# A change to a kernel

A Trainium2 kernel in raw Bass. Each change is traced through the code before it is run; then its result is given, and at the end why.

## The inputs

From the reference program:

~~~python
D_MODEL = 1024
BATCH = 1
SEQ = 256
DEPTH = 1
DEC_BATCH = 8
DEC_SEQ = 8
PAST_LEN = 2048
PAGE_SIZE = 128
D_MIX = D_MODEL
D_CONV = D_MIX // 2
D_HGRN = D_MIX - D_CONV
CONV_WIDTH = 3
CONV_GROUPS = 8
HGRN_EXPAND = 128
HGRN_HEADS = D_HGRN // HGRN_EXPAND
DK = HGRN_EXPAND
DV = D_HGRN // HGRN_HEADS
CHUNK = 64
N_EXPERTS = 32
TOP_K = 4
D_FF = D_MODEL
SWIGLU_LIMIT = 7.0
SWIGLU_ALPHA = 1.702
EPS = 1e-6
D_PROJ = 3 * D_CONV + 4 * D_HGRN
kernel_name = "hybrid_shortconv_hgrn2_moe_step"
_drawn_inputs = setup_inputs
def setup_inputs(seed: int = 0) -> dict:
    key = jax.random.key(seed)
    ks = jax.random.split(key, 24)
    nrm = lambda k, s, sc: jax.random.normal(k, s, jnp.float32) * sc
    return {
        "x_prompt": nrm(ks[0], (BATCH, SEQ, D_MODEL), 1.0),
        "x_sample": nrm(ks[1], (DEC_BATCH, DEC_SEQ, D_MODEL), 1.0),
        "state_conv": nrm(ks[2], (DEPTH, DEC_BATCH, CONV_WIDTH - 1, D_CONV), 1.0),
        "state_hgrn": nrm(ks[3], (DEPTH, DEC_BATCH, HGRN_HEADS, DK, DV), 0.3),
        "lb_logits": nrm(ks[4], (DEPTH + 1, D_HGRN), 0.5),
        "norm_mix_w": 1.0 + nrm(ks[5], (DEPTH, D_MODEL), 0.02),
        "w_in": nrm(ks[6], (DEPTH, D_MODEL, D_PROJ), D_MODEL ** -0.5),
        "conv_w": nrm(ks[7], (DEPTH, CONV_WIDTH, D_CONV), CONV_WIDTH ** -0.5),
        "conv_b": nrm(ks[8], (DEPTH, D_CONV), 0.01),
        "gnorm_w": 1.0 + nrm(ks[9], (DEPTH, D_HGRN), 0.02),
        "w_out": nrm(ks[10], (DEPTH, D_MIX, D_MODEL), D_MIX ** -0.5),
        "norm_ffn_w": 1.0 + nrm(ks[11], (DEPTH, D_MODEL), 0.02),
        "router_w": nrm(ks[12], (DEPTH, D_MODEL, N_EXPERTS), D_MODEL ** -0.5),
        "router_b": nrm(ks[13], (DEPTH, N_EXPERTS), 0.01),
        "w_gate": nrm(ks[14], (DEPTH, N_EXPERTS, D_MODEL, D_FF), D_MODEL ** -0.5),
        "b_gate": nrm(ks[15], (DEPTH, N_EXPERTS, D_FF), 0.01),
        "w_up": nrm(ks[16], (DEPTH, N_EXPERTS, D_MODEL, D_FF), D_MODEL ** -0.5),
        "b_up": nrm(ks[17], (DEPTH, N_EXPERTS, D_FF), 0.01),
        "w_down": nrm(ks[18], (DEPTH, N_EXPERTS, D_FF, D_MODEL), D_FF ** -0.5),
        "b_down": nrm(ks[19], (DEPTH, N_EXPERTS, D_MODEL), 0.01),
        "final_norm_w": 1.0 + nrm(ks[20], (D_MODEL,), 0.02),
    }
def setup_inputs(seed=0):
    import zlib
    import numpy as np
    out = dict(_drawn_inputs(seed))
    spreads = {}
    factors = {'b_gate': 8.0, 'b_up': 22.028, 'b_down': 8.0, 'final_norm_w': 8.622}
    for name, (base, spread) in spreads.items():
        noise = np.random.default_rng([zlib.crc32(name.encode()), seed]).standard_normal(out[name].shape)
        drawn = base * np.exp(spread * noise) if base else spread * noise
        out[name] = __import__('jax').numpy.asarray(drawn.astype(out[name].dtype))
    for name, factor in factors.items():
        out[name] = (out[name] * factor).astype(out[name].dtype)
    return out
~~~

## The kernel

This version passes the check below. Parts that the changes do not touch are left out, as marked.

~~~python
import concourse.bass as bass
from concourse import mybir
from contextlib import ExitStack
def hybrid_shortconv_hgrn2_moe_step(nc, A):
    f32, bf16, u8 = mybir.dt.float32, mybir.dt.bfloat16, mybir.dt.uint8
    i32, u32 = mybir.dt.int32, mybir.dt.uint32
    ALU, ACT, AX = mybir.AluOpType, mybir.ActivationFunctionType, mybir.AxisListType
    D = 1024
    KT = D // 128
    NP, NSEQ, LS = 256, 8, 8
    NT = NP + NSEQ * LS
    TOK = [(0, 128), (128, 128), (256, 64)]
    NH = 4
    E = 32
    SLOTS = 64
    ROUNDS = NT // SLOTS
    HALF = D // 2
    WIDE = [D, D, HALF]
    TOPK = 4
    LIMIT, ALPHA, EPS = 7.0, 1.702, 1e-6
# ... lines 21 to 24 left out
    LPE = 12
    MATS = 3 * E
    GROUP_AT = (8, 12, 0, 4, 16)
    NG_ = len(GROUP_AT)
    SLOTS_IN_RING = 4 * NG_
    FIRST = 2
# ... lines 31 to 41 stand in the diff
        special = (L_S0, L_S0 + 1, L_S0 + NR, L_S0 + NR + 1, L_BIAS, L_BIAS + 1)
        return 16 * sum(1 for q in range(L % NR, L + 1, NR) if q not in special)
# ... lines 44 to 60 left out
    LAST = [0, 6, 3]
# ... lines 62 to 66 left out
    with ctx:
        def sb(name, shape, dt=f32):
            return ctx.enter_context(nc.sbuf_tensor(name, shape, dt))
        def sem(name):
            return ctx.enter_context(nc.semaphore(name))
        ring = sb("ring", [128, SLOTS_IN_RING, 2048])
        x = sb("x", [128, 2 * D + HALF])
        R1 = sb("R1", [128, 5120])
        RT = sb("RT", [128, 2560])
        R4 = sb("R4", [128, 2656])
# ... lines 77 to 79 left out
        def view(region, at, pattern=None, **kw):
            n = 1
            for v in kw.pop("shape"):
                n *= v
            ap = region[:, at:at + n]
            return ap.rearrange(pattern, **kw) if pattern else ap
        xb = [x[:, 0:D], x[:, D:2 * D], x[:, 2 * D:2 * D + HALF]]
# ... lines 87 to 92 left out
        yout = view(R1, 0, "p (b d) -> p b d", shape=(3, D), b=3)
        junk2 = view(R1, 3072, shape=(D,))
# ... lines 95 to 106 left out
        h2f = view(RT, 0, "p (b d) -> p b d", shape=(2, D), b=2)
        kTok = view(R3, 1280, "p (n d) -> p n d", shape=(10, 128), n=10)
        stP = view(RT, 0, "p (h d) -> p h d", shape=(4, 128), h=4)
        tailT = view(RT, 512, shape=(512,))
# ... lines 111 to 125 stand in the diff
        roundStart = consts[:, 546:554]
        seqMask = consts[:, 554:562]
        expId = consts[:, 562:594]
        levMask = sb("levMask", [128, NLEV, 128], u8)
        fold = sb("fold", [128, 64])
        fours = sb("fours", [128, E])
        halfIota = sb("halfIota", [128, 4 * SLOTS])
        levMaskS = sc[:, 3, 384:432].bitcast(u8).rearrange("p (l t) -> p l t", l=3)
# ... lines 134 to 143 stand in the diff
        oml = sb("oml", [128, 4])
        epsT = sb("epsT", [128, 1])
        tail = sb("tail", [128, 4, 18])
        st = sb("st", [128, 24])
# ... lines 148 to 151 left out
        ex = sb("ex", [128, 3, 4])
        comb = sb("comb", [128, 3, E + 1])
        sel = sb("sel", [128, 3, E], bf16)
        posm = sb("posm", [128, 3, E + 1])
# ... lines 156 to 162 stand in the diff
        lateIn = [sem(f"late_in{g}") for g in range(NG_)]
        endIn = sem("end_in")
# ... lines 165 to 167 left out
        s0Out, stOut, tailOut, yOut = sem("s0_out"), sem("state_out"), sem("tail_out"), sem("y_out")
        parMM, histMM, xTMM, projMM, levMM, oMM = sem("par_mm"), sem("hist_mm"), sem("xT_mm"), sem("proj_mm"), sem("lev_mm"), sem("o_mm")
# ... lines 170 to 172 left out
        wUsed = sem("w_used")
        xgMM, gtMM, xgTMM, hidTMM, scatMM = sem("xg_mm"), sem("gt_mm"), sem("xgT_mm"), sem("hidT_mm"), sem("scat_mm")
# ... lines 175 to 180 left out
        sigDone, xgOut, gtOut, hidTOut = sem("sig_done"), sem("xg_out"), sem("gt_out"), sem("hidT_out")
        finSq, finRoot = sem("fin_sq"), sem("fin_root")
# ... lines 183 to 186 left out
                                                         sem("sel_done"), sem("pos_out"))
        h2Parts, roundsDone, histOut, epsOut, maskOut = (sem("h2_parts"), sem("rounds_done"), sem("hist_out"), sem("eps_out"),
# ... lines 189 to 196 stand in the diff
        busyOut = sem("busy_out")
        identIn, foldOut, foldMM, finFoldMM, earlyP = sem("ident_in"), sem("fold_out"), sem("fold_mm"), sem("fin_fold_mm"), sem("early_p")
        rwOut = sem("rw_out")
        lgPartMM, lgPartOut = sem("lg_part_mm"), sem("lg_part_out")
        vSelDone, s0Scaled, tailIn, biasDone, biasPart, biasRest, ehDone = (sem("vsel_done"), sem("s0_scaled"), sem("tail_in"),
# ... lines 202 to 215 left out
        START = 1
        def bank(h):
            return 2 + 2 * (h % 2) + h // 2
        def credit(eng, *sems):
            for s in sems:
# ... lines 221 to 229 stand in the diff
                        one_round(r)
                        close_round(r)
# ... lines 232 to 239 stand in the diff
        def _(sp):
            def load_matrix(i, e, m):
                g = i % NG_
                at = GROUP_AT[g]
                sp.dma_start(ring[:, at:at + 4, :].rearrange("p s n -> p (s n)"), w_exp[m][e]).then_inc(groupIn[g], 16)
                sp.sem_inc(lateIn[g], 16)
            def load_half(i, e, m, half):
                g = i % NG_
                at = GROUP_AT[g] + 2 * half
                sp.dma_start(ring[:, at:at + 2, :].rearrange("p s n -> p (s n)"),
                             w_exp[m][e, :, 4 * D * half:4 * D * half + 4 * D]).then_inc((groupIn, lateIn)[half][g], 16)
# ... lines 251 to 269 left out
            sp.dma_start(rw[:], A["router_w"][0].rearrange("(k p) e -> p k e", p=128)).then_inc(routerIn, 16)
            sp.dma_start(rb[:], A["router_b"][0].partition_broadcast(128)).then_inc(routerIn, 16)
            sp.wait_ge(projMM, load_done(L_BIAS + 1 - NR))
            for m in range(3):
                for part in range(4):
                    sp.dma_start(biasRaw[32 * part:32 * part + 32, D * m:D * m + D], b_exp[m]).then_inc(biasIn, 16)
            for c in range(4):
                sp.wait_ge(projMM, load_done(L_WOUT + c - NR))
                sp.dma_start(slot_k(L_WOUT + c, D), w_out[:, 2 * c:2 * c + 2, :]).then_inc(ringIn[(L_WOUT + c) % NR], 16)
# ... lines 279 to 299 stand in the diff
                    load_half(i, e, m, 0)
                    if i == MATS - 1:
                        sp.wait_ge(wUsed, used(3))
                        load_quarter(i, e, m, 2, lateIn[i % NG_])
                        sp.wait_ge(wUsed, used(4))
                        load_quarter(i, e, m, 3, endIn)
                    else:
                        sp.wait_ge(wUsed, used(4))
                        load_half(i, e, m, 1)
# ... lines 309 to 336 stand in the diff
            sp.wait_ge(tailOut, 32)
        @block.gpsimd
        def _(pool):
# ... lines 340 to 346 left out
            for p in range(2):
                pool.tensor_tensor(vSel[p], v[:, 2, 128 * p:128 * p + 128].unsqueeze(1).broadcast_to([128, 4, 128]),
                                   seqMask[:, 0:4].unsqueeze(2).broadcast_to([128, 4, 128]), ALU.mult).then_inc(vSelDone, 1)
# ... lines 350 to 354 left out
            def pick(value, par):
                pool.sem_inc(aloneP, 1)
                pool.tensor_copy(eh[:, par, :], expCol[:, value].broadcast_to([128, SLOTS])).then_inc(ehDone, 1)
            pool.wait_ge(tailIn, 1)
            def one_round(r):
                pool.wait_ge(ehDone, r * (E + 1) + START)
# ... lines 361 to 371 stand in the diff
            further_rounds(pool, one_round)
        @block.scalar
        def _(act):
            credit(act, sigDone, xgOut, gtOut, hidTOut, yHigh, yMid)
            act.dma_start(parRows[:], A["par_rows"]).then_inc(parIn, 16)
            act.dma_start(histRows[0:16, :], A["state_conv"][0].rearrange("b w c -> (b w) c")).then_inc(histIn, 16)
            act.wait_ge(epsOut, 1)
            act.activation(st[:, 22:23], epsT[:], ACT.Sqrt).then_inc(warm, 1)
            for b in range(3):
# ... lines 381 to 384 left out
                if b < 2:
                    act.wait_ge(ssqDone, b + 1)
                    total = st[:, b:b + 1]
# ... lines 388 to 479 left out
            def bring_table(func, n):
                act.wait_ge(warm, n)
                act.activation(st[:, 22:23], epsT[:], func).then_inc(warm, 1)
# ... lines 483 to 499 left out
            act.activation(tailT[0:18, :], ps[0:18, 7, :], ACT.Copy).then_inc(tailTOut, 1)
            act.wait_ge(tailTOut, 1)
            act.dma_start(A["new_conv_prompt"][0, 0], tailT[0:2, :]).then_inc(tailOut, 16)
# ... lines 503 to 559 stand in the diff
            def did(ins, s=step):
                ins.then_inc(s, 1)
                count[s.name] = count.get(s.name, 0) + 1
                return s, count[s.name]
            def need(*done):
# ... lines 565 to 571 stand in the diff
            did(dve.memset(u[:, :, 0:2], 0.0))
            did(dve.memset(comb[:], 0.0))
            did(dve.memset(posm[:], 0.0))
            did(dve.memset(lg[:], 0.0))
            def scale_rows(b):
                dve.wait_ge(rootDone, b + 1)
                need(did(dve.reciprocal(st[:, 6 + b:7 + b], st[:, 3 + b:4 + b])))
                TS(xs[b], xb[b], st[:, 6 + b:7 + b], None, ALU.mult).then_inc(scaleDone, 1)
            LB, CW, CB, GN, NM, NF, NG = 0, 8, 20, 24, 28, 36, 44
            def norm_columns(b):
                t0, n = TOK[b]
# ... lines 583 to 821 left out
            def one_round(r):
                p0, e0 = r * (E + 1), r * E
                def prepare(m, col):
                    dve.wait_ge(xgMM, m + START)
                    dve.wait_ge(gtMM, m + START)
                    for b in range(3):
                        ins = spread(b, col)
                    ins.then_inc(prep, 1)
                def keep_gates(m, col, par):
                    dve.tensor_copy(gates[:, par, :], comb[:, :, col].rearrange("p b o -> p (b o)")).then_inc(gatesDone, 1)
                def gathered(m):
                    dve.wait_ge(xgTMM, m + 1 + START)
                    TT(xgT.rearrange("p (c a s) -> p c a s", c=4, a=2),
# ... lines 835 to 846 stand in the diff
                    dve.wait_ge(yMid, e + START)
                    TT(yrest, ps[:, 2, :], ysb[0], ALU.subtract).then_inc(yRest, 1)
# ... lines 849 to 854 stand in the diff
                else:
                    count_rounds()
                gathered(p0)
                if isinstance(r, int):
                    weigh(0, 3)
                keep_gates(p0, slice(0, 1), buf(0))
                if isinstance(r, int):
# ... lines 862 to 920 stand in the diff
            pe.wait_ge(busyOut, 1)
# ... lines 922 to 928 stand in the diff
                return ins
            for b in range(3):
# ... lines 931 to 934 left out
                if b == 0:
                    pe.wait_ge(ssqDone, 3)
                    pe.wait_ge(foldOut, 1)
                    sum_halves(st[:, 2:3], ps[:, 7, 0:1]).then_inc(foldMM, 1)
# ... lines 939 to 1190 left out
            def one_round(r):
                p0, e0 = r * (E + 1), r * E
                def gather(m):
                    pe.wait_ge(prep, m + 1 + START)
                    pe.wait_ge(xgTOut, m + START)
                    if not isinstance(m, int) or m > 0:
                        gather_block(0)
                        gather_block(1)
                    gather_block(2).then_inc(xgMM, 1)
                def turn_gates(m):
                    pe.wait_ge(roundsDone, 1)
                    pe.wait_ge(prep, m + 1 + START)
                    pe.wait_ge(gtOut, m + START)
                    for b, (t0, n) in enumerate(TOK):
                        ins = MM(ps[:, 5, t0:t0 + n], P[0:n, b, :], identb[0:n, 0:n], start=True, stop=True)
                    ins.then_inc(gtMM, 1)
                def turn(m):
                    pe.wait_ge(xgOut, m + 1 + START)
# ... lines 1209 to 1233 stand in the diff
                    for k in range(KT):
                        if k == 0:
# ... lines 1236 to 1246 stand in the diff
                            if k // 2 < len(between):
                                between[k // 2]()
                def fourth(ap, c):
                    return ap.rearrange("p (q j) -> p j q", j=4)[:, c, :]
                half_c = lambda ap: (lambda k: ap[:, 128 * (k % 4) + 64 * (k // 4):128 * (k % 4) + 64 * (k // 4) + 64])
                gather(p0)
                turn_gates(p0)
                if isinstance(r, int):
                    stay_busy(1)
# ... lines 1256 to 1327 stand in the diff
        ("new_hgrn_sample", (1, 8, 4, 128, 128))]
def _constants():
    import numpy as np
# ... lines 1331 to 1339 left out
    return consts, np.ascontiguousarray(np.stack(lev, axis=1).astype(np.float32))
def kernel(**inputs):
# ... lines 1342 to 1344 left out
    nc = bacc.Bacc("TRN2", target_bir_lowering=False, num_devices=1, dynamic_dma_scratch_size=1024)
# ... lines 1346 to 1353 stand in the diff
    for n, shape in _OUT:
# ... lines 1355 to 1358 left out
~~~

## The check

Each version is built for the chip and then run in the instruction-level simulator with its race detector on. The run must end, and the outputs must be finite and agree with the reference within bounds. A version can fail by a data race, a semaphore race, a deadlock, NaN or inf, wrong values, a read of memory that it has not written, or a refusal by the build. The simulator fills memory that was never written with NaN and refuses most reads of bytes that still belong to an earlier tile.

## Change 1, to the kernel above

~~~diff
--- before.py
+++ after.py
@@ -31,11 +31,17 @@
     PER_LOOP = NG_
     LOOPS = (E - FIRST) // PER_LOOP
     ML = 3 * PER_LOOP
+    I_GATE, I_UP, I_DOWN = [0] + [3 * j - 1 for j in range(1, E)], [1] + [3 * j for j in range(1, E)], [3 * j + 4 for j in range(E - 1)] + [MATS - 1]
+    BEFORE_LOOP = I_GATE[FIRST]
     HALVES_TO, HALVES_FROM = 12, MATS - 12
+    def matrix_of(i):
+        for m, at in enumerate((I_GATE, I_UP, I_DOWN)):
+            if i in at:
+                return at.index(i), m
+    def used_after(at, j):
+        return 4 * (at[j] + 1)
     def buf(j):
-        return (0, 1, 0, 1, 2)[(j - FIRST) % PER_LOOP]
-    def buf_before(j):
-        return buf(j - 1) if j else buf(E - 1)
+        return j % PER_LOOP
     def loads_of(g):
         return len(range(g, MATS, NG_))
     def ring_value(L):
@@ -111,15 +117,19 @@
         x2T = view(R1, 3840, "p (k t) -> p k t", shape=(8, 128), k=8)
         lgPart = view(R1, 4864, shape=(128,))
         ga, gs, gu, xgs, xgT = [view(RT, 512 * n, shape=(512,)) for n in range(5)]
-        hidT, gt, hid, yrest = ga, gs, gu, xgs
+        gt, hid, yrest, yLast = gs, gu, xgs, xgT
+        hidT = view(R1, 3840, shape=(512,))
         ysb = R1[:, 4608:5120].bitcast(bf16).rearrange("p (s d) -> p s d", s=2)
         ysb = [ysb[:, 0, :], ysb[:, 1, :], R4[:, 2400:2656].bitcast(bf16)]
+        gates = view(R4, 1856, "p (n b) -> p n b", shape=(PER_LOOP, 3), n=PER_LOOP)
         cv = view(R4, 0, "p (c t) -> p c t", shape=(4, NT), c=4)
         u = view(R4, 1280, "p (c t) -> p c t", shape=(4, NT + 2 + 2 * NSEQ), c=4)
         junk = view(R4, 0, shape=(D,))
         bias3 = R4[:, 0:1536].bitcast(bf16).rearrange("p (m d) -> p m d", m=3)
         oh = view(R4, 1536, "p (b k e) -> p b k e", shape=(3, TOPK, E), b=3, k=TOPK)
-        PT = R4[:, 1920:2400].bitcast(bf16).rearrange("p (n t) -> p n t", n=3)
+        PT = [R4[:, at:at + NT // 2].bitcast(bf16) for at in (1920, 2080, 2240, 1536, 1696)]
+        fnwAll = ring[:, GROUP_AT[1], :]
+        fnw = [fnwAll[:, 0:D], fnwAll[:, 0:D], fnwAll[:, D:D + HALF]]
         consts = sb("consts", [128, 128 * 4 + 34 + 8 + 8 + 32])
         ident, tri, ones, iota2 = [consts[:, 128 * n:128 * n + 128] for n in range(4)]
         expCol = consts[:, 512:546]
@@ -134,10 +144,9 @@
         trib = sb("trib", [128, 128], bf16)
         onesb = sb("onesb", [128, 128], bf16)
         identb = sb("identb", [128, 128], bf16)
-        gates = sb("gates", [128, 3, 3])
         rw = sb("rw", [128, 8, E])
         rb = sb("rb", [128, E])
-        parRows = sb("parRows", [60, 128])
+        parRows = sb("parRows", [52, 128])
         par = sb("par", [128, 52])
         lbW = sb("lbW", [128, 5, 4])
         lb = sb("lb", [128, 4])
@@ -156,7 +165,8 @@
         cmax = sb("cmax", [128, 1])
         roundsT = sb("rounds", [128, 1], i32)
         P = sb("P", [128, 4, 2 * SLOTS], bf16)
-        eh = sb("eh", [128, 3, SLOTS], bf16)
+        eh = sb("eh", [128, PER_LOOP, SLOTS], bf16)
+        PTLast = sb("PTLast", [128, NT])
         ps = ctx.enter_context(nc.psum_tensor("ps", [128, 8, 512], f32))
         ringIn = [sem(f"ring_in{s}") for s in range(NR)]
         groupIn = [sem(f"group_in{g}") for g in range(NG_)]
@@ -189,8 +199,8 @@
                                                          sem("mask_out"))
         prep, gatesDone, aDone, uDone, tDone = sem("prep"), sem("gates_done"), sem("a_done"), sem("u_done"), sem("t_done")
         hidDone, xgTOut, accDone = sem("hid_done"), sem("xgT_out"), sem("acc_done")
-        posShift, moeDone, finDone, normed = sem("pos_shift"), sem("moe_done"), sem("fin_done"), sem("normed")
-        lastMM, fnwMM = sem("last_mm"), sem("fnw_mm")
+        posShift, finDone, normed = sem("pos_shift"), sem("fin_done"), sem("normed")
+        finScale, fnwIn, ptLastOut = sem("fin_scale"), sem("fnw_in"), sem("pt_last_out")
         yHigh, yRest, yMid, yLow = sem("y_high"), sem("y_rest"), sem("y_mid"), sem("y_low")
         aloneP, aloneV, aloneT = sem("alone_pool"), sem("alone_dve"), sem("alone_pe")
         warm = sem("warm")
@@ -221,9 +231,12 @@
                 eng.sem_inc(s, START)
         def count_of_rounds(eng):
             return eng.value_load(roundsT[0:1, :], min_val=1, max_val=ROUNDS)
-        def further_rounds(eng, one_round, close_round=lambda r: None, rounds=None):
+        def further_rounds(eng, one_round, close_round=lambda r: None, rounds=None, ending=lambda: None):
             rounds = count_of_rounds(eng) if rounds is None else rounds
-            with eng.If(rounds > 1):
+            with eng.If(rounds < 2):
+                ending()
+                eng.nop()
+            with eng.Else():
                 close_round(0)
                 with eng.Fori(1, ROUNDS) as r:
                     with eng.If(rounds > r):
@@ -232,8 +245,7 @@
                         eng.nop()
                     with eng.Else():
                         eng.nop()
-                eng.nop()
-            with eng.Else():
+                ending()
                 eng.nop()
         block = ctx.enter_context(nc.Block())
         @block.sync
@@ -279,21 +291,21 @@
             for i in range(2):
                 for before in range(GROUP_AT[i], GROUP_AT[i] + 4):
                     sp.wait_ge(projMM, load_done(before))
-                load_matrix(i, 0, i)
+                load_matrix(i, *matrix_of(i))
             sp.wait_ge(stSOut, NH)
             sp.dma_start(A["new_hgrn_sample"][0].rearrange("b h k v -> k (b h) v"), s0).then_inc(s0Out, 16)
             sp.wait_ge(mixDone, NH)
             sp.wait_ge(stSMM, 2)
             sp.wait_ge(vSelDone, 2)
-            load_half(4, 1, 1, 0)
+            load_half(4, *matrix_of(4), 0)
             sp.wait_ge(s0Out, 16)
             sp.wait_ge(biasDone, 1)
-            load_matrix(2, 0, 2)
+            load_matrix(2, *matrix_of(2))
             sp.wait_ge(woutMM, 3)
-            load_matrix(3, 1, 0)
-            load_half(4, 1, 1, 1)
+            load_matrix(3, *matrix_of(3))
+            load_half(4, *matrix_of(4), 1)
             for i in range(NG_, MATS):
-                e, m = i // 3, i % 3
+                e, m = matrix_of(i)
                 used = lambda n: 4 * (i - NG_) + n + START
                 if i < HALVES_TO or i >= HALVES_FROM:
                     sp.wait_ge(wUsed, used(2))
@@ -309,28 +321,36 @@
                 else:
                     sp.wait_ge(wUsed, used(4))
                     load_matrix(i, e, m)
-                if i % ML == 3 * FIRST - 1 and 3 * FIRST < i < MATS - 1:
-                    sp.sem_inc(endIn, 16)
             sp.wait_ge(roundsDone, 1)
+            NEXT = MATS - NG_ + 2
             def all_loads(r):
-                for i in range(3 * FIRST):
+                for i in range(BEFORE_LOOP):
                     sp.wait_ge(wUsed, r * (LPE * E) + 4 * max(0, i - NG_ + 1) + START)
-                    load_matrix(i, i // 3, i % 3)
+                    load_matrix(i, *matrix_of(i))
                 with sp.Fori(0, LOOPS) as it:
-                    for n in range(ML):
-                        i = 3 * FIRST + n
+                    for i in range(BEFORE_LOOP, BEFORE_LOOP + ML):
                         sp.wait_ge(wUsed, r * (LPE * E) + it * (4 * ML) + (4 * (i - NG_ + 1) + START))
-                        load_matrix(i, it * PER_LOOP + i // 3, i % 3)
-                    sp.sem_inc(endIn, 16)
-            further_rounds(sp, all_loads)
+                        j, m = matrix_of(i)
+                        load_matrix(i, it * PER_LOOP + j, m)
+                sp.wait_ge(wUsed, r * (LPE * E) + 4 * (MATS - NG_) + START)
+                load_matrix(MATS - 1, E - 1, 2)
+                sp.sem_inc(endIn, 16)
+                sp.wait_ge(wUsed, r * (LPE * E) + 4 * NEXT + START)
             yp = A["y_prompt"][0].rearrange("(b p) d -> b p d", p=128)
             ys = A["y_sample"].rearrange("s t d -> (s t) d")
-            for b in range(2):
-                sp.wait_ge(finDone, b + 1)
-                sp.dma_start(yp[b], yout[:, b, :]).then_inc(yOut, 16)
-            sp.wait_ge(finDone, 3)
-            for half in range(2):
-                sp.dma_start(ys[:, HALF * half:HALF * half + HALF], yout[64 * half:64 * half + 64, 2, 0:HALF]).then_inc(yOut, 16)
+            def outputs():
+                sp.wait_ge(wUsed, 4 * NEXT + START)
+                sp.dma_start(fnw[0], A["final_norm_w"].partition_broadcast(128)).then_inc(fnwIn, 16)
+                for half in range(2):
+                    w = A["final_norm_w"][HALF * half:HALF * half + HALF]
+                    sp.dma_start(fnw[2][64 * half:64 * half + 64], w.partition_broadcast(64)).then_inc(fnwIn, 16)
+                for b in range(2):
+                    sp.wait_ge(finDone, b + 1)
+                    sp.dma_start(yp[b], yout[:, b, :]).then_inc(yOut, 16)
+                sp.wait_ge(finDone, 3)
+                for half in range(2):
+                    sp.dma_start(ys[:, HALF * half:HALF * half + HALF], yout[64 * half:64 * half + 64, 2, 0:HALF]).then_inc(yOut, 16)
+            further_rounds(sp, all_loads, ending=outputs)
             sp.wait_ge(yOut, 64)
             sp.wait_ge(s0Out, 16)
             sp.wait_ge(stOut, 16)
@@ -361,11 +381,10 @@
                 pool.wait_ge(wUsed, r * (LPE * E) + START)
                 pick(slice(0, 1), buf(0))
                 for j in range(FIRST):
-                    pool.wait_ge(wUsed, r * (LPE * E) + LPE * j + START)
                     pick(slice(j + 1, j + 2), buf(j + 1))
                 with pool.Fori(0, LOOPS) as it:
                     for j in range(FIRST, FIRST + PER_LOOP):
-                        pool.wait_ge(wUsed, r * (LPE * E) + (it * (LPE * PER_LOOP) + LPE * j) + START)
+                        pool.wait_ge(wUsed, r * (LPE * E) + (it * (LPE * PER_LOOP) + used_after(I_GATE, j - 1)) + START)
                         pick(bass.ds(it * PER_LOOP + (j + 1), 1), buf(j + 1))
             one_round(0)
             pool.wait_ge(roundsDone, 1)
@@ -503,57 +522,76 @@
             act.dma_start(A["new_conv_sample"][0].rearrange("b w c -> (b w) c"), tailT[2:18, :]).then_inc(tailOut, 16)
             def one_round(r):
                 p0, e0 = r * (E + 1), r * E
-                def keep_rows(m, scattered):
+                def keep_rows(m, split):
                     act.wait_ge(xgMM, m + 1 + START)
                     act.wait_ge(xgTMM, m + START)
-                    act.wait_ge(yLow, scattered + START)
+                    act.wait_ge(yLow, split + START)
                     act.activation(xgs, ps[:, 3, :], ACT.Copy).then_inc(xgOut, 1)
                 def keep_slots(m, scattered, par):
                     act.wait_ge(gtMM, m + 1 + START)
                     act.wait_ge(scatMM, scattered + START)
-                    act.activation(PT[:, par, :], ps[:, 5, 0:NT], ACT.Copy).then_inc(gtOut, 1)
+                    act.activation(PT[par], ps[:, 5, 0:NT], ACT.Copy).then_inc(gtOut, 1)
+                def sigmoid(e):
+                    act.wait_ge(aDone, e + 1 + START)
+                    act.wait_ge(hidDone, e + START)
+                    act.activation(gs, ga, ACT.Sigmoid, scale=ALPHA).then_inc(sigDone, 1)
+                def keep_hidden(e):
+                    act.wait_ge(hidTMM, e + 1 + START)
+                    act.activation(hidT, ps[:, 4, :], ACT.Copy).then_inc(hidTOut, 1)
                 keep_rows(p0, e0)
                 keep_slots(p0, e0 * 3, buf(0))
                 if isinstance(r, int):
                     for b in range(3):
                         exps(b)
                     bring_table(ACT.Sigmoid, 2)
+                sigmoid(e0)
+                keep_rows(p0 + 1, e0)
+                keep_hidden(e0)
+                keep_slots(p0 + 1, e0 * 3, buf(1))
                 def experts(it, these):
                     for j in these:
                         e = e0 + (it * PER_LOOP + j)
                         m = p0 + (it * PER_LOOP + (j + 1))
-                        act.wait_ge(aDone, e + 1 + START)
-                        act.wait_ge(hidDone, e + START)
-                        act.activation(gs, ga, ACT.Sigmoid, scale=ALPHA).then_inc(sigDone, 1)
-                        keep_rows(m, e)
-                        act.wait_ge(hidTMM, e + 1 + START)
-                        act.wait_ge(wUsed, e * LPE + START)
-                        act.activation(hidT, ps[:, 4, :], ACT.Copy).then_inc(hidTOut, 1)
-                        keep_slots(m, e * 3 + 3, buf(j + 1))
-                        act.wait_ge(wUsed, e * LPE + LPE + START)
-                        act.wait_ge(scatMM, e * 3 + 3 + START)
+                        before = e0 + (it * PER_LOOP + (j - 1))
+                        sigmoid(e)
+                        keep_rows(m, before)
+                        keep_slots(m, before * 3, buf(j + 1))
+                        act.wait_ge(wUsed, r * (LPE * E) + it * (LPE * PER_LOOP) + used_after(I_DOWN, j - 1) + START)
+                        act.wait_ge(scatMM, before * 3 + START)
                         act.activation(ysb[0], ps[:, 2, :], ACT.Copy).then_inc(yHigh, 1)
-                        act.wait_ge(yRest, e + 1 + START)
+                        keep_hidden(e)
+                        act.wait_ge(yRest, before + 1 + START)
                         act.activation(ysb[1], yrest, ACT.Copy).then_inc(yMid, 1)
-                experts(0, range(FIRST))
+                experts(0, range(1, FIRST))
                 with act.Fori(0, LOOPS) as it:
                     experts(it, range(FIRST, FIRST + PER_LOOP))
+                act.wait_ge(gtOut, p0 + E + START)
+                act.wait_ge(scatMM, e0 * 3 + START)
+                act.activation(PTLast[:], PT[buf(E - 1)], ACT.Copy).then_inc(ptLastOut, 1)
+                act.wait_ge(wUsed, (r + 1) * (LPE * E) + START)
+                act.wait_ge(xgTOut, p0 + (E + 1) + START)
+                act.activation(yLast[:, 0:256], ps[:, 2, 0:256], ACT.Copy).then_inc(yHigh, 1)
+                act.sem_inc(yMid, 1)
+            def norms():
+                bring_table(ACT.Sqrt, 3)
+                for b in range(3):
+                    act.wait_ge(accDone, 3 * (E - 1) + b + 1 + START)
+                    if b:
+                        act.wait_ge(finSq, b)
+                    act.activation(junk2[:, 0:WIDE[b]], xb[b], ACT.Square, accum_out=st[:, b:b + 1]).then_inc(finSq, 1)
+                    if b < 2:
+                        act.wait_ge(finSq, b + 1)
+                        total = st[:, b:b + 1]
+                    else:
+                        act.wait_ge(finFoldMM, 1)
+                        total = ps[:, 5, 0:1]
+                    act.activation(st[:, 3 + b:4 + b], total, ACT.Sqrt, bias=epsT[:], scale=1.0 / D).then_inc(finRoot, 1)
+            def close_round(r):
+                act.wait_ge(accDone, (r + 1) * (3 * E) + START)
+                act.nop()
             one_round(0)
             act.wait_ge(roundsDone, 1)
-            further_rounds(act, one_round)
-            bring_table(ACT.Sqrt, 3)
-            for b in range(3):
-                act.wait_ge(moeDone, b + 1)
-                if b:
-                    act.wait_ge(finSq, b)
-                act.activation(junk2[:, 0:WIDE[b]], xb[b], ACT.Square, accum_out=st[:, b:b + 1]).then_inc(finSq, 1)
-                if b < 2:
-                    act.wait_ge(finSq, b + 1)
-                    total = st[:, b:b + 1]
-                else:
-                    act.wait_ge(finFoldMM, 1)
-                    total = ps[:, 3, 0:1]
-                act.activation(st[:, 3 + b:4 + b], total, ACT.Sqrt, bias=epsT[:], scale=1.0 / D).then_inc(finRoot, 1)
+            further_rounds(act, one_round, close_round, ending=norms)
         @block.vector
         def _(dve):
             count = {}
@@ -565,7 +603,6 @@
                 for s, n in done:
                     dve.wait_ge(s, n)
             credit(dve, posShift, prep, gatesDone, yRest, yLow, aDone, uDone, tDone, hidDone, xgTOut, accDone)
-            dve.sem_inc(accDone, 3)
             TT, TS, STT = dve.tensor_tensor, dve.tensor_scalar, dve.scalar_tensor_tensor
             did(dve.memset(epsT[:], EPS), epsOut)
             dve.memset(busy, 1.0).then_inc(busyOut, 1)
@@ -835,12 +872,12 @@
                        ps[:, 3, :].rearrange("p (c a s) -> p c a s", c=4, a=2),
                        par[:, NG:NG + 8].rearrange("p (a c) -> p c a", a=2).unsqueeze(3).broadcast_to([128, 4, 2, SLOTS]),
                        ALU.mult).then_inc(xgTOut, 1)
-                def add_rows(m0, e, par):
-                    dve.wait_ge(gatesDone, m0 + START)
+                def add_rows(m0, e, par, banks=(6, 6, 6)):
+                    dve.wait_ge(gatesDone, m0 + 1 + START)
                     for b in range(3):
                         dve.wait_ge(scatMM, e * 3 + (b + 1) + START)
                         dve.wait_ge(accDone, e * 3 + b + START)
-                        rows = ps[:, 6:8, :].rearrange("p a n -> p (a n)") if b < 2 else ps[:, 6, :]
+                        rows = ps[:, banks[b]:banks[b] + 2, :].rearrange("p a n -> p (a n)") if b < 2 else ps[:, banks[b], :]
                         STT(xb[b], rows, gates[:, par, b:b + 1], xb[b], ALU.mult, ALU.add).then_inc(accDone, 1)
                 def split_rows(e):
                     dve.wait_ge(yHigh, e + 1 + START)
@@ -849,6 +886,10 @@
                     dve.wait_ge(yMid, e + 1 + START)
                     dve.wait_ge(yRest, e + 1 + START)
                     TT(ysb[2], yrest, ysb[1], ALU.subtract).then_inc(yLow, 1)
+                if not isinstance(r, int):
+                    dve.wait_ge(prep, p0 + START)
+                    dve.sem_inc(aloneV, 1)
+                    TS(posm[:], posm[:], -float(SLOTS), None, ALU.add).then_inc(posShift, 1)
                 dve.wait_ge(posShift, r + START)
                 if not isinstance(r, int):
                     prepare(p0, slice(0, 1))
@@ -862,59 +903,55 @@
                     dve.wait_ge(tailOut, 32)
                     dve.wait_ge(roundsDone, 1)
                     rounds.append(count_of_rounds(dve))
+                def gate_up(e, m, col, j, used, rows=()):
+                    prepare(m, col)
+                    if rows:
+                        add_rows(*rows)
+                    dve.wait_ge(wUsed, used + used_after(I_GATE, j) + START)
+                    TS(ga, ps[:, 0, :], LIMIT, None, ALU.min).then_inc(aDone, 1)
+                    dve.wait_ge(aDone, e + 1 + START)
+                    dve.wait_ge(sigDone, e + 1 + START)
+                    TT(gt, ga, gs, ALU.mult).then_inc(tDone, 1)
+                    dve.wait_ge(wUsed, used + used_after(I_UP, j) + START)
+                    dve.wait_ge(hidTMM, e + START)
+                    TS(gu, ps[:, 1, :], LIMIT, -LIMIT, ALU.min, ALU.max).then_inc(uDone, 1)
+                    dve.wait_ge(tDone, e + 1 + START)
+                    dve.wait_ge(uDone, e + 1 + START)
+                    STT(hid, gu, 1.0, gt, ALU.add, ALU.mult).then_inc(hidDone, 1)
+                    keep_gates(m, col, buf(j + 1))
+                    gathered(m)
+                gate_up(e0, p0 + 1, slice(1, 2), 0, r * (LPE * E))
                 def experts(it, these):
                     for j in these:
                         e = e0 + (it * PER_LOOP + j)
                         m = p0 + (it * PER_LOOP + (j + 1))
                         col = slice(j + 1, j + 2) if isinstance(it, int) else bass.ds(it * PER_LOOP + (j + 1), 1)
-                        prepare(m, col)
-                        if not isinstance(e, int) or e > 0:
-                            add_rows(p0 + (it * PER_LOOP + j), e, buf_before(j))
-                        dve.wait_ge(wUsed, e * LPE + 4 + START)
-                        TS(ga, ps[:, 0, :], LIMIT, None, ALU.min).then_inc(aDone, 1)
-                        dve.wait_ge(aDone, e + 1 + START)
-                        dve.wait_ge(sigDone, e + 1 + START)
-                        TT(gt, ga, gs, ALU.mult).then_inc(tDone, 1)
-                        dve.wait_ge(wUsed, e * LPE + 8 + START)
-                        dve.wait_ge(hidTMM, e + START)
-                        TS(gu, ps[:, 1, :], LIMIT, -LIMIT, ALU.min, ALU.max).then_inc(uDone, 1)
-                        dve.wait_ge(tDone, e + 1 + START)
-                        dve.wait_ge(uDone, e + 1 + START)
-                        STT(hid, gu, 1.0, gt, ALU.add, ALU.mult).then_inc(hidDone, 1)
-                        dve.wait_ge(accDone, e * 3 + 3 + START)
-                        keep_gates(m, col, buf(j + 1))
-                        gathered(m)
-                        split_rows(e)
-                experts(0, range(FIRST))
+                        rows = (p0 + (it * PER_LOOP + (j - 2)), e0 + (it * PER_LOOP + (j - 2)), buf(j - 2)) if j > 1 else ()
+                        gate_up(e, m, col, j, r * (LPE * E) + it * (LPE * PER_LOOP), rows)
+                        split_rows(e0 + (it * PER_LOOP + (j - 1)))
+                experts(0, range(1, FIRST))
                 with dve.Fori(0, LOOPS) as it:
                     experts(it, range(FIRST, FIRST + PER_LOOP))
-                dve.wait_ge(prep, p0 + (E + 1) + START)
-                dve.sem_inc(aloneV, 1)
-                TS(posm[:], posm[:], -float(SLOTS), None, ALU.add).then_inc(posShift, 1)
-                dve.wait_ge(accDone, (e0 + E) * 3 + START)
-                dve.wait_ge(xgTOut, (r + 1) * (E + 1) + START)
-                dve.sem_inc(aloneV, 1)
+                add_rows(p0 + (E - 2), e0 + (E - 2), buf(E - 2))
+                dve.wait_ge(wUsed, (r + 1) * (LPE * E) + START)
+                dve.wait_ge(xgTOut, p0 + (E + 1) + START)
+                dve.tensor_copy(yLast[:, 256:512], ps[:, 2, 256:512]).then_inc(yLow, 1)
+                dve.sem_inc(yRest, 1)
+                add_rows(p0 + (E - 1), e0 + (E - 1), buf(E - 1), LAST)
             rounds = []
             one_round(0)
-            further_rounds(dve, one_round, rounds=rounds[0])
-            def final_scale(b):
-                fnw = ps[:, 4:6, :].rearrange("p a n -> p (a n)") if b < 2 else ps[:, 2, :]
-                dve.wait_ge(finRoot, b + 1)
-                need(did(dve.reciprocal(st[:, 6 + b:7 + b], st[:, 3 + b:4 + b])))
-                STT(yout[:, b, 0:WIDE[b]], xb[b], st[:, 6 + b:7 + b], fnw, ALU.mult, ALU.mult).then_inc(finDone, 1)
-            for b in range(3):
-                dve.wait_ge(lastMM, b + 1)
-                rows = ps[:, LAST[b]:LAST[b] + 2, :].rearrange("p a n -> p (a n)") if b < 2 else ps[:, LAST[b], :]
-                STT(xb[b], rows, gates[:, buf(E - 1), b:b + 1], xb[b], ALU.mult, ALU.add).then_inc(moeDone, 1)
-            dve.wait_ge(moeDone, 3)
-            dve.wait_ge(fnwMM, 1)
-            for b in range(3):
-                final_scale(b)
+            def scales():
+                dve.wait_ge(fnwIn, 48)
+                for b in range(3):
+                    dve.wait_ge(finRoot, b + 1)
+                    dve.reciprocal(st[:, 6 + b:7 + b], st[:, 3 + b:4 + b]).then_inc(finScale, 1)
+                    dve.wait_ge(finScale, b + 1)
+                    STT(yout[:, b, 0:WIDE[b]], xb[b], st[:, 6 + b:7 + b], fnw[b], ALU.mult, ALU.mult).then_inc(finDone, 1)
+            further_rounds(dve, one_round, rounds=rounds[0], ending=scales)
         @block.tensor
         def _(pe):
             MM, TR = pe.matmul, pe.transpose
             credit(pe, wUsed, xgMM, gtMM, xgTMM, hidTMM, scatMM)
-            pe.sem_inc(scatMM, 3)
             def keep_busy(n):
                 for _ in range(n):
                     MM(ps[:, 1, :], busy[:, 0:128], busy[:, 128:640], start=True, stop=True)
@@ -922,7 +959,7 @@
             keep_busy(8)
             pe.wait_ge(identIn, 16)
             pe.wait_ge(parIn, 16)
-            TR(ps[:, 0, 0:52], parRows[0:52], ident[0:52, 0:52]).then_inc(parMM, 1)
+            TR(ps[:, 0, 0:52], parRows[:], ident[0:52, 0:52]).then_inc(parMM, 1)
             def sum_halves(column, out):
                 for half in range(2):
                     ins = MM(out[64 * half:64 * half + 64], fold[:], column, start=True, stop=True)
@@ -1209,25 +1246,28 @@
                     for c in range(4):
                         ins = TR(ps[:, 3, 128 * c:128 * c + 128], fourth(xgs, c), ident)
                     ins.then_inc(xgTMM, 1)
-                def scatter(b, e, par):
+                def scatter(b, e, m, par):
                     t0, n = TOK[b]
+                    if b == 0:
+                        pe.wait_ge(yLow, e + 1 + START)
+                        pe.wait_ge(yMid, e + 1 + START)
+                        pe.wait_ge(gtOut, m + 1 + START)
                     pe.wait_ge(accDone, e * 3 + b + START)
                     if n == 64:
                         pe.sem_inc(aloneT, 1)
                     for part in range(3):
                         for half in range(2):
                             to = ps[:, 6 + half, :] if b < 2 else ps[64 * half:64 * half + 64, 6, :]
-                            ins = MM(to, PT[64 * half:64 * half + 64, par, t0:t0 + n],
+                            ins = MM(to, PT[par][64 * half:64 * half + 64, t0:t0 + n],
                                      ysb[part][64 * half:64 * half + 64, :], start=(part == 0), stop=(part == 2))
                     ins.then_inc(scatMM, 1)
-                def product(mat, bank, lhs, e, it, j, between=(), operand=None):
+                def product(mat, lhs, i, it, par, between=(), operand=None):
                     shape, cols = (in_fours, half_of) if mat < 2 else (lambda ap: ap, lambda ap, half: ap[:, 512 * half:512 * half + 512])
                     for half in range(2):
-                        MM(shape(ps[64 * half:64 * half + 64, bank, :]), eh[:, buf(j), :], cols(bias3[:, mat, :], half),
+                        MM(shape(ps[64 * half:64 * half + 64, mat, :]), eh[:, par, :], cols(bias3[:, mat, :], half),
                            start=True, stop=False)
                     if operand:
                         pe.wait_ge(*operand)
-                    i = 3 * j + mat
                     g = i % NG_
                     at = GROUP_AT[g]
                     arrived = r * (16 * loads_of(g)) + it * (16 * ML // NG_) + 16 * (i // NG_) + 16
@@ -1236,11 +1276,11 @@
                             pe.wait_ge(groupIn[g], arrived)
                         if k == 4:
                             pe.wait_ge(lateIn[g], arrived)
-                        if k == 6 and i == 3 * (FIRST + PER_LOOP) - 1:
-                            pe.wait_ge(endIn, (r * LOOPS + it) * 16 + 16)
+                        if k == 6 and i == MATS - 1:
+                            pe.wait_ge(endIn, r * 16 + 16)
                         w = ring[:, at + k // 2, D * (k % 2):D * (k % 2) + D]
                         for half in range(2):
-                            ins = MM(shape(ps[64 * half:64 * half + 64, bank, :]), lhs(k), cols(w, half),
+                            ins = MM(shape(ps[64 * half:64 * half + 64, mat, :]), lhs(k), cols(w, half),
                                      start=False, stop=(k == KT - 1))
                         if k % 2:
                             ins.then_inc(wUsed, 1)
@@ -1256,72 +1296,68 @@
                 turn(p0)
                 if isinstance(r, int):
                     stay_busy(3)
+                def gate_up(e, m, j, it, between=()):
+                    pe.wait_ge(ehDone, m + 1 + START)
+                    pe.wait_ge(xgTOut, m + 1 + START)
+                    pe.wait_ge(aDone, e + START)
+                    product(0, half_c(xgT), I_GATE[j], it, buf(j), between)
+                    pe.wait_ge(uDone, e + START)
+                    product(1, half_c(xgT), I_UP[j], it, buf(j))
+                    gather(m + 1)
+                def down(e, j, it, between):
+                    pe.wait_ge(yRest, e + START)
+                    product(2, half_c(hidT), I_DOWN[j], it, buf(j), between, operand=(hidTOut, e + 1 + START))
+                def turn_hidden(e):
+                    pe.wait_ge(hidDone, e + 1 + START)
+                    pe.wait_ge(hidTOut, e + START)
+                    for c in range(4):
+                        ins = TR(ps[:, 4, 128 * c:128 * c + 128], fourth(hid, c), ident)
+                    ins.then_inc(hidTMM, 1)
+                gate_up(e0, p0, 0, 0)
+                turn_hidden(e0)
+                turn_gates(p0 + 1)
+                turn(p0 + 1)
                 def experts(it, these):
                     for j in these:
-                        e = e0 + (it * PER_LOOP + j)
-                        m0 = p0 + (it * PER_LOOP + j)
-                        m = p0 + (it * PER_LOOP + (j + 1))
-                        def scatter_before(b, e=e, m0=m0, j=j):
-                            if b == 0:
-                                pe.wait_ge(yLow, e + START)
-                                pe.wait_ge(yMid, e + START)
-                                pe.wait_ge(gtOut, m0 + START)
-                            scatter(b, e, buf_before(j))
-                        pe.wait_ge(ehDone, m + START)
-                        pe.wait_ge(xgTOut, m + START)
-                        pe.wait_ge(aDone, e + START)
-                        product(0, 0, half_c(xgT), e, it, j, [lambda: None] + [lambda b=b: scatter_before(b) for b in range(3)]
-                                if not isinstance(e, int) or e > 0 else [])
-                        pe.wait_ge(uDone, e + START)
-                        product(1, 1, half_c(xgT), e, it, j)
-                        gather(m)
-                        pe.wait_ge(hidDone, e + 1 + START)
-                        pe.wait_ge(hidTOut, e + START)
-                        for c in range(4):
-                            ins = TR(ps[:, 4, 128 * c:128 * c + 128], fourth(hid, c), ident)
-                        ins.then_inc(hidTMM, 1)
-                        turn_gates(m)
-                        turn(m)
-                        pe.wait_ge(yRest, e + START)
-                        product(2, 2, half_c(hidT), e, it, j, operand=(hidTOut, e + 1 + START))
-                experts(0, range(FIRST))
+                        e, m = e0 + (it * PER_LOOP + j), p0 + (it * PER_LOOP + j)
+                        before = e0 + (it * PER_LOOP + (j - 1))
+                        after = p0 + (it * PER_LOOP + (j + 1))
+                        e2, m2 = e0 + (it * PER_LOOP + (j - 2)), p0 + (it * PER_LOOP + (j - 2))
+                        gate_up(e, m, j, it, [lambda: None] + [lambda b=b: scatter(b, e2, m2, buf(j - 2)) for b in range(3)] if j > 1 else [])
+                        down(before, j - 1, it, [lambda: turn_gates(after), lambda: turn(after)])
+                        turn_hidden(e)
+                experts(0, range(1, FIRST))
                 with pe.Fori(0, LOOPS) as it:
                     experts(it, range(FIRST, FIRST + PER_LOOP))
+                down(e0 + (E - 1), E - 1, 0, [lambda b=b: scatter(b, e0 + (E - 2), p0 + (E - 2), buf(E - 2)) for b in range(3)])
+                pe.wait_ge(ptLastOut, r + 1)
+                pe.wait_ge(yHigh, e0 + E + START)
+                pe.wait_ge(yLow, e0 + E + START)
+                pe.wait_ge(xgTOut, p0 + (E + 1) + START)
+                for b, (t0, n) in enumerate(TOK):
+                    if b == 1:
+                        pe.wait_ge(accDone, (e0 + (E - 1)) * 3 + START)
+                    for half in range(2):
+                        to = ps[:, LAST[b] + half, :] if b < 2 else ps[64 * half:64 * half + 64, LAST[b], :]
+                        ins = MM(to, PTLast[64 * half:64 * half + 64, t0:t0 + n], yLast[64 * half:64 * half + 64, :],
+                                 start=True, stop=True)
+                    ins.then_inc(scatMM, 1)
             def close_round(r):
                 p0, e0 = r * (E + 1), r * E
                 pe.wait_ge(yMid, e0 + E + START)
-                pe.wait_ge(yLow, e0 + E + START)
+                pe.wait_ge(yRest, e0 + E + START)
                 pe.wait_ge(accDone, (e0 + E) * 3 + START)
-                pe.wait_ge(xgTOut, p0 + (E + 1) + START)
                 pe.wait_ge(gtOut, p0 + (E + 1) + START)
                 pe.sem_inc(aloneT, 1)
+            def fold_final():
+                pe.wait_ge(gtOut, (E + 1) + START)
+                pe.wait_ge(finSq, 3)
+                sum_halves(st[:, 2:3], ps[:, 5, 0:1]).then_inc(finFoldMM, 1)
             one_round(0)
             pe.wait_ge(roundsDone, 1)
-            further_rounds(pe, one_round, close_round)
-            pe.wait_ge(accDone, E * 3 + START)
-            pe.wait_ge(xgTOut, (E + 1) + START)
-            pe.wait_ge(gtOut, (E + 1) + START)
-            for part, ready in enumerate((yHigh, yMid, yLow)):
-                pe.wait_ge(ready, E + START)
-                for b, (t0, n) in enumerate(TOK):
-                    for half in range(2):
-                        to = ps[:, LAST[b] + half, :] if b < 2 else ps[64 * half:64 * half + 64, LAST[b], :]
-                        ins = MM(to, PT[64 * half:64 * half + 64, buf(E - 1), t0:t0 + n],
-                                 ysb[part][64 * half:64 * half + 64, :], start=(part == 0), stop=(part == 2))
-                    if part == 2:
-                        ins.then_inc(lastMM, 1)
-            FN = 52
-            for k in range(D // 128):
-                row = ident[0:FN + 8, FN + k:FN + k + 1]
-                at = 128 * (k % 4)
-                MM(ps[:, 4 + k // 4, at:at + 128], row.broadcast_to([FN + 8, 128]), parRows[:], start=True, stop=True)
-                half = slice(64 * (k // 4), 64 * (k // 4) + 64)
-                ins = MM(ps[half, 2, at:at + 128], row.broadcast_to([FN + 8, 64]), parRows[:], start=True, stop=True)
-            ins.then_inc(fnwMM, 1)
-            pe.wait_ge(finSq, 3)
-            sum_halves(st[:, 2:3], ps[:, 3, 0:1]).then_inc(finFoldMM, 1)
+            further_rounds(pe, one_round, close_round, ending=fold_final)
 _IN = ["x_prompt", "x_sample", "state_conv", "state_hgrn", "w_in", "w_out", "router_w", "router_b", "w_gate", "b_gate",
-       "w_up", "b_up", "w_down", "b_down"]
+       "w_up", "b_up", "w_down", "b_down", "final_norm_w"]
 _ROWS = ["lb_logits", "conv_w", "conv_b", "gnorm_w", "norm_mix_w", "norm_ffn_w"]
 _OUT = [("y_prompt", (1, 256, 1024)), ("y_sample", (8, 8, 1024)), ("new_conv_prompt", (1, 1, 2, 512)),
         ("new_hgrn_prompt", (1, 1, 4, 128, 128)), ("new_conv_sample", (1, 8, 2, 512)),
@@ -1346,8 +1382,7 @@
     arrays = {n: np.ascontiguousarray(inputs[n]) for n in _IN}
     arrays["par_rows"] = np.concatenate([np.ascontiguousarray(inputs[n]).reshape(-1, 128) for n in _ROWS])
     fours = np.ascontiguousarray(inputs["norm_ffn_w"]).reshape(128, 2, 4).transpose(1, 2, 0).reshape(8, 128)
-    last = np.ascontiguousarray(inputs["final_norm_w"]).reshape(8, 128)
-    arrays["par_rows"] = np.concatenate([arrays["par_rows"], fours, last])
+    arrays["par_rows"] = np.concatenate([arrays["par_rows"], fours])
     arrays["consts"], arrays["lev_mask"] = _constants()
     aps = {n: nc.dram_tensor("in_" + n, a.shape, mybir.dt.from_np(a.dtype), kind="ExternalInput").ap()
            for n, a in arrays.items()}
~~~

### Trace

1. The hunks, in order.
   - Tables: `I_GATE/I_UP/I_DOWN`, `BEFORE_LOOP`, `matrix_of`, `used_after`, `buf(j) = j % 5`.
   - Views: `hidT` to R1 3840, `gates` to R4 1856, five `PT`, `fnw` in ring slot 12, `yLast = xgT`.
   - Tiles: `parRows` 52 rows, `eh` of 5, new `PTLast`.
   - Semaphores: `finScale`, `fnwIn`, `ptLastOut` in; `moeDone`, `lastMM`, `fnwMM` out.
   - `further_rounds` takes an `ending` in both branches.
   - SP: loads by `matrix_of`, one `endIn`, `outputs`. Pool: `pick` timing.
   - ACT: reordered experts, a `yLast` half, `norms`.
   - DVE: `gate_up`, `add_rows` two experts late, `scales`.
   - PE: `gate_up`, `down`, `turn_hidden`, new last scatter, `fold_final`.
   - Host: `final_norm_w` becomes an input; `par_rows` shrinks.

2. Matrix order. Gates are 0, 2, 5, ..., 92; ups 1, 3, 6, ..., 93; downs 4, 7, ..., 94, then 95. All 96 appear once. PE runs gate0, up0, gate1, up1, down0, then gate j, up j, down j-1 for j=2.., and down31 last, so use order equals index order. In the loop at `it`=5, j=6, the last down is 19+75=94, expert 30. Round-0 `used(n)` waits 4(i-5)+n+1, which is matrix i-5. `arrived` for 95 is 16*19+16=320 and group 0 has 20 loads. `endIn` gets 16 once per round and `r * 16 + 16` is waited once. Closed.

3. Further-round loads: `BEFORE_LOOP`=5, then 5..19 with 15 per trip up to 94, then 95 after 4*91 uses, which is matrix 90. i=7 gives `matrix_of` (1, 2), so expert 5*it+1. Closed.

4. Does `fnw` overwrite live weights? Slot 12 belongs to group 1, whose last matrix is 91, used at count 368. `NEXT`=93 makes SP wait 372+1. The three DMAs give `fnwIn` 48, and `dve.wait_ge(fnwIn, 48)` takes the full total. Each half of `fnw[2]` sits on partitions 64*half, as in `xb[2]`. Closed.

5. `par_rows`: 8+12+4+4+8+8=44 plus 8 is 52, equal to `parRows` and the 52x52 identity. Columns 44 to 51 still serve `NG`.

6. R4 overlap. `oh` is 1536..1920; `PT[3]` 1536..1696, `PT[4]` 1696..1856, `gates` 1856..1871. Is `oh` still read? `keep_gates(p0, ...)` follows `weigh(0, 3)` directly and reads `comb` with no wait of its own. The body of `weigh` is left out, so its final wait is not visible. `PT[3]` is first written for m=3, after a `prep` from a later DVE instruction. No fault shows.

7. R1 overlap. `hidT` 3840..4352 covers part of `x2T` and meets `ysb` (4608) nowhere. `junk2` ends at 4096, but `norms` first waits `accDone` 94+START, which follows the last scatter, hence `down(31)`. Other views of R1 are left out. `yout` is written after that same chain.

8. First trips. PE `gate_up(e0)` ends with `gather(1)`, needing `prep` 2, which DVE issues first in its `gate_up`. `turn_hidden(0)` needs `hidDone`, which needs ACT's `sigmoid`. `turn(1)` needs `keep_rows(1)`, which ACT issues before `keep_hidden(0)`. At j=1, `down(0)` holds `turn_gates(2)` and `turn(2)`; ACT issues `keep_rows(2)`, `keep_slots(2)`, waits `wUsed` 20, copies bank 2, then does `keep_hidden(1)`, whose `hidTMM` follows `down(0)`. No cycle.

9. Middle trip j=2: DVE `prepare(3)`, then `add_rows` for expert 0 waits `scatMM` 1..3, issued by PE inside gate 2. Those scatters wait `yLow` 1, from `split_rows(0)` in the previous DVE trip. `scatter` b=1 waits `accDone` 1, which DVE supplies before waiting for gate 2. Is `hidT` overwritten early? ACT waits for `used_after(I_DOWN, j - 1)` before `keep_hidden(e)`. Is `yrest` (=`xgs`) written before `turn` ends? `gathered(m)` waits `xgTMM` m+1 first. Closed.

10. Credits. Removing three extra counts from `accDone` and `scatMM` matches the new `e*3+b+1`. 32 experts add 96; `norms` waits 94, 95, 96 plus START. The `add_rows` calls cover 0..29 in the loop, then 30 and 31.

11. Rings of five. `gates` for m overwrites m-5, added in trip m-3, before `keep_gates` in trip m-1. `PT` for m=j+1 waits scatters through j-2, and m-5 is older. `eh` for j+1 waits gate j-1 (matrix 3j-4), while its old user's down is 3j-8. Closed.

12. Last expert. ACT copies `PT[1]` to `PTLast` after `gtOut` 32+START; m=32 goes to buffer 2. Then `yLast` is written after `wUsed` 384+START and `xgTOut` 33+START, so matrix 93 no longer reads `xgT` and the m=32 write has landed. PE waits `yHigh`, `yLow` at 32. Banks are 0,1 (`hidDone` 32 observed, after both reads), 6,7 (`accDone` 93), and 3 (`xgTOut` 33). DVE reads `LAST` banks 0:2, 6:8, 3. `PTLast` and `yLast` are both fp32, each output is 512 columns, one bank, and precision does not fall.

13. Do the two `yLast` copies meet? ACT reads `ps[:, 2, 0:256]` and DVE `ps[:, 2, 256:512]`, both released by the same `wUsed` and `xgTOut`, with nothing between them. The Trainium skill's page "PSUM — Partial Sum Buffer" says that two engines in one bank and quadrant at once raise a collision, even for reads of disjoint columns. That is a real hardware hazard. As a memory race it has two reads only, of different bytes, and disjoint SBUF writes. Whether the detector flags two reads is not shown, so this stays open.

14. `sem_inc(yRest)` and `sem_inc(yMid)` come with no data. Bank 2's real readers signal `yLow` and `yHigh`, both awaited before the last scatter, and earlier increments were observed (`scatter(30)` waits `yMid` 31). Closed.

15. Endings. Each is emitted in both branches and executed once. `fold_final` writes bank 5 after `gtOut` 33 and `finSq` 3; ACT reads it after `finFoldMM`. `finScale` orders each reciprocal before its use. `yOut` reaches 64. In later rounds `posShift` is raised before it is awaited at `r + START`, and ACT's `close_round` keeps `norms` behind the last sums.

16. Space. Growth is 256 (`eh`) + 1280 (`PTLast`) - 36 (`gates`) = 1500 bytes. Tiles are left out of the listing, so no total can be formed; a refusal stays possible.

17. Weighing. Order, counts and lifetimes close. The riskiest new access is the paired read of bank 2. Its write side is closed by `act.wait_ge(wUsed, (r + 1) * (LPE * E) + START)` and its DVE twin, its read against read by nothing. The forecast is a pass, with a bank conflict as the leading alternative and space behind it.

Verdict before the run: it passes the check (chance of passing: 71 in 100).

### Result

The version failed with a data race.

~~~text
PsumBankConflict: PSUM bank conflict (core 0): DVE READ(ps) and the earlier Activation READ(ps) both use PSUM bank 2, partitions 0-31, and nothing orders them: the earlier instruction is Activation instruction #267 and engine DVE is only synchronized with Activation instructions through #265.
Prior Instruction I-1187 : ACT Activation wait:S[xgT_out]>=34 out=[dt.float32@RT_set+2048:[[2560, 128], [1, 256]]] in=[dt.float32@ps_set+1024:[[4096, 128], [1, 256]], 0, 1, 0] func=ActivationFunctionType.Copy  update:S[y_high]++1
Current Instruction I-2462 : DVE TensorCopy wait:S[xgT_out]>=34 out=[dt.float32@RT_set+2304:[[2560, 128], [1, 256]]] in=[dt.float32@ps_set+1280:[[4096, 128], [1, 256]]]  update:S[y_low]++1
~~~

## Trying a fix

Step 13 found this fault and left it open. I-1187 (Activation, `update:S[y_high]`) and I-2462 (DVE, `update:S[y_low]`) both wait `xgT_out` 34 and read halves of bank 2. DVE is synchronized with Activation only through #265, below #267. DVE must await the last `yHigh`, count `e0 + E + START`.

~~~diff
--- before.py
+++ after.py
@@ -936,4 +936,5 @@
                 dve.wait_ge(wUsed, (r + 1) * (LPE * E) + START)
                 dve.wait_ge(xgTOut, p0 + (E + 1) + START)
+                dve.wait_ge(yHigh, e0 + E + START)
                 dve.tensor_copy(yLast[:, 256:512], ps[:, 2, 256:512]).then_inc(yLow, 1)
                 dve.sem_inc(yRest, 1)
~~~

`yHigh` gains 31 counts in the expert trips and one from the last copy, so `e0 + E + START` is exactly that copy's completion. ACT needs only earlier DVE work before it, and PE already waits for both copies, so no cycle arises. No tile or count changes. The remaining risk is a second fault that the bank conflict stopped from showing, perhaps in the last scatter, the endings or left-out R1 views. Chance of passing: 80 in 100.

The patched version passed the check.

The run confirms that the wait on `yHigh` removes the reported conflict and that no second fault shows in the simulator; the patched version was not run on a chip. It cures the fault: DVE reads its half only after ACT has read the other. It gives up the overlap of those two copies and keeps the rest of the change. The printed code shows no other unordered pair of this kind to mend.

## Why change 1 failed

The deciding rule is on the Trainium skill's page "PSUM — Partial Sum Buffer": two engines may not access one bank and quadrant together, reads included. The waits on PE and on `xgTOut` order each read after earlier work, not after the other read.

Before the change, ACT alone read bank 2 first, as `ysb[0]`. DVE then read it in `split_rows`, behind `yHigh` at `e + 1 + START`. The new ending dropped that wait.

A chip would be exposed too. The page measured ScalarE-read against VectorE-read raising `PSUM_COLLISION`, status 1004, mostly with wrong data. In the failing version both copies wait for the same two counts, so an overlap is possible; this kernel was not run on a chip.

The trace in hindsight. Step 13 found the exact pair and cited the right rule, then set it aside: "As a memory race it has two reads only, of different bytes". It left open whether the detector flags reads, although the rule it had just cited goes by bank and quadrant and includes them. The result counts this conflict as a data race.

Step 17 repeated that the read against read is closed "by nothing", yet forecast a pass. A hazard that no wait closes should have decided the forecast.

Recounted, the counts in steps 2, 3, 4, 8, 10, 11 and 16 stand: matrix 94 for expert 30, `NEXT` 93, the `eh` reuse at 3j-8, and the growth of 1500 bytes. Step 16's space doubt had no total behind it; the patched version keeps the same tiles and built.

To carry over. When a change splits the evacuation of one PSUM bank between ScalarE and VectorE, look for a wait, direct or through another engine, that puts one read after the other, unless the two reads keep to different quadrants. The same holds for any two accesses of two engines to one bank and quadrant. A shared wait on the matmuls does not order them, and disjoint columns in the same quadrants do not keep them apart.
